# A change to a kernel

A Trainium2 kernel in raw Bass. Each change is traced through the code before it is run; then its result is given, and at the end why.

## The inputs

From the reference program:

~~~python
D_MODEL = 1024
BATCH = 1
SEQ = 1024
DEPTH = 1
DEC_BATCH = 8
DEC_SEQ = 4
PAST_LEN = 8192
PAGE_SIZE = 128
HEAD_DIM = 64
D_A = D_MODEL // 2
N_HEADS_A = D_A // HEAD_DIM
DILATED_PATTERNS = ((128, 1), (512, 4), (2048, 16))
MAX_WINDOW = max(w for w, _ in DILATED_PATTERNS)
BAND_BLOCK = 128
POOL_WINDOWS = (2, 4, 8, 16)
N_POOL_GROUPS = len(POOL_WINDOWS)
D_B = D_MODEL // 4
POOL_GROUP_DIM = D_B // N_POOL_GROUPS
POOL_BUF = max(POOL_WINDOWS) - 1
D_C = D_MODEL // 4
N_HEADS_C = D_C // HEAD_DIM
N_MEM = 256
D_MIX = D_A + D_B + D_C
D_IN = 3 * D_A + D_B + D_C
SPLITS = (D_A, 2 * D_A, 3 * D_A, 3 * D_A + D_B)
N_EXPERT_GROUPS = 4
EXPERTS_PER_GROUP = 8
TOP_K_INNER = 2
D_EXPERT = D_MODEL // 4
DN_ALPHA = (2.0 * DEPTH) ** 0.25
DN_BETA = (8.0 * DEPTH) ** -0.25
LN_EPS = 1e-5
ATTN_SCALE = HEAD_DIM ** -0.5
kernel_name = "hymba_dilated_pool_hmoe_step"
~~~

The reference program's inputs, by name, type and shape:

~~~text
x_prompt: float32 [1, 1024, 1024]
x_sample: float32 [8, 4, 1024]
cache_win_k: float32 [1, 8, 2048, 8, 64]
cache_win_v: float32 [1, 8, 2048, 8, 64]
state_pool: float32 [1, 8, 15, 256]
cache_mem_k: float32 [1, 8, 256, 4, 64]
cache_mem_v: float32 [1, 8, 256, 4, 64]
mem_prompt: float32 [1, 256, 1024]
w_in: float32 [1, 1024, 2048]
w_mem_kv: float32 [1, 1024, 512]
w_pool: float32 [1, 4, 64, 64]
pool_scale: float32 [1, 256]
w_o: float32 [1, 1024, 1024]
ln1_g: float32 [1, 1024]
ln1_b: float32 [1, 1024]
ln2_g: float32 [1, 1024]
ln2_b: float32 [1, 1024]
w_r1: float32 [1, 1024, 4]
b_r1: float32 [1, 4]
w_r2: float32 [1, 4, 1024, 8]
b_r2: float32 [1, 4, 8]
w_gate: float32 [1, 4, 8, 1024, 256]
w_up: float32 [1, 4, 8, 1024, 256]
w_down: float32 [1, 4, 8, 256, 1024]
~~~

## The kernel

This version passes the check below. Parts that the changes do not touch are left out, as marked.

~~~python
from contextlib import ExitStack
import concourse.bass as bass
import numpy as np
from concourse import mybir
F32 = mybir.dt.float32
F32R = mybir.dt.float32r
U32 = mybir.dt.uint32
ALU = mybir.AluOpType
ACT = mybir.ActivationFunctionType
AX = mybir.AxisListType
P = 128
D = 1024
KT = D // P
SEQ = 1024
DB, DT = 8, 4
SMP = DB * DT
TOK = SEQ + SMP
CH = SEQ // P + 1
# ... lines 19 to 25 left out
NG, EPG = 4, 8
NE = NG * EPG
DE = 256
ALPHA = 2.0 ** 0.25
EPS = 1e-5
QS = -(HD ** -0.5)
MASKED = 1e30
# ... lines 33 to 40 left out
CAP = 112
# ... lines 42 to 49 left out
def shape_constants():
# ... lines 51 to 70 left out
    tri = (np.arange(P)[:, None] < np.arange(P)[None, :]).astype(np.float32)
    iota = np.broadcast_to(np.arange(P), (P, P))
# ... lines 73 to 79 left out
        self.eng, self.sem, self.n = eng, sem, 0
# ... lines 81 to 84 left out
def build(nc, I, O):
    ctx = ExitStack()
    with ctx:
        def sem(name):
            return ctx.enter_context(nc.semaphore(name))
        def overlay(name, off, a, b):
            with ExitStack() as place:
                if off:
                    place.enter_context(nc.sbuf_tensor(name + "_before", [P, off], F32))
# ... lines 94 to 107 left out
        PS = ctx.enter_context(nc.psum_tensor("psum", [P, 8 * 512], F32))
        CS = ctx.enter_context(nc.sbuf_tensor("consts", [P, 4 * P + 34 + 2 * CH], F32))
        ST = ctx.enter_context(nc.sbuf_tensor("stats", [P, 420], F32))
        h1_d = nc.dram_tensor("h1_d", [TOK, D], F32, kind="Internal").ap()
        pair_d = nc.dram_tensor("pair_d", [NPAIR, D], F32, kind="Internal").ap()
        def at(off, *dims):
            n = int(np.prod(dims))
            v, = (t[:, off - lo:off - lo + n] for lo, hi, t in arenas if lo <= off and off + n <= hi)
            if len(dims) == 2:
                v = v.rearrange("p (a b) -> p a b", a=dims[0])
            elif len(dims) == 3:
                v = v.rearrange("p (a b c) -> p a b c", a=dims[0], b=dims[1])
            elif len(dims) == 4:
                v = v.rearrange("p (a b c d) -> p a b c d", a=dims[0], b=dims[1], c=dims[2])
            return v
        def bank(n):
            return PS[:, 512 * n:512 * n + 512]
        ident, tri, ones, iota = (CS[:, P * n:P * n + P] for n in range(4))
        pool_inv = CS[:, 4 * P:4 * P + 34].rearrange("p (a b) -> p a b", a=2)
        tok1 = CS[:, 4 * P + 34:4 * P + 34 + CH]
        valid = CS[:, 4 * P + 34 + CH:4 * P + 34 + 2 * CH]
# ... lines 129 to 150 left out
        SA, SBF = at(27024 + 3584, 2, DB, PB + DT), at(31120 + 3584, 2, DB, PB + DT)
        WO = at(27024, KT, D)
# ... lines 153 to 162 stand in the diff
        SIL = [at(8192 + 256 * s, DE) for s in range(2)]
        ACTV = [at(8704 + 256 * s, DE) for s in range(2)]
        AT = [at(15872 + 256 * s, 2, P) for s in range(2)]
        YS = [at(9216 + D * s, D) for s in range(2)]
        OXGT, OSIL = at(20624, KT, P), at(8192, 2, P)
        GB2 = at(0, 2, D)
        YP = [at(off, 2, D) for off in (18576, 20624, 22672, 24720, 27024, 29072, 31120, 33168, 44688)]
        RF = [at(2048 + D * c, D) for c in range(CH)]
        SPARE = at(11264, D)
        MN, DEN, RD = ST[:, 0:96], ST[:, 96:192], ST[:, 192:288]
        SMN, SDEN, SRD = ST[:, 288:291], ST[:, 291:294], ST[:, 294:297]
        BN = ST[:, 300:300 + 24].rearrange("p (c s) -> p c s", c=2)
        MV = ST[:, 330:330 + 4 * CH].rearrange("p (c s) -> p c s", c=CH)
# ... lines 176 to 179 left out
        RT = ctx.enter_context(nc.sbuf_tensor("routing", [P, 72], F32))
        FLAG = at(35300, 1).bitcast(U32)
        CNT, NB = at(35301, NE), at(35333, NE)
        EB = at(35365, BLOCKS).bitcast(U32)
        OPOS, OVAL = at(15872 + 512, 2, CH), at(15872 + 530, 2, CH, 4)
# ... lines 185 to 200 left out
        s_T, s_Td, s_Ta, s_PV, s_OB = sem("s_T"), sem("s_Td"), sem("s_Ta"), sem("s_PV"), sem("s_OB")
# ... lines 202 to 214 stand in the diff
        s_past = sem("s_past")
        s_wh, s_wl = sem("s_wh"), sem("s_wl")
# ... lines 217 to 224 left out
        o_pos, o_eb, o_oh, o_ohx, o_idx = (sem(n) for n in ("o_pos", "o_eb", "o_oh", "o_ohx", "o_idx"))
# ... lines 226 to 231 left out
        def row_sum(c):
# ... lines 233 to 235 left out
            return PS[:, 1024 * (j % 4):1024 * (j % 4) + 1024]
        def summed(eng, c):
            if c % 4:
                eng.wait_ge(s_ysum, PE_SUM.index(c) + 1)
# ... lines 240 to 246 stand in the diff
        W_G = {"q": 0, "k": 1, "v": 2, "u": 3, "m": 4}
        W_SLOT = [0, 1, 0, 1, 0]
# ... lines 249 to 257 left out
        for dest, grp, scale in ((QT, "q", QS), (KTT, "k", 1.0)):
# ... lines 259 to 308 left out
        def wo_parts(k):
            return WO[:, k, :], WOH[:, k, :], WOL[:, k, :]
        def cat_parts(c):
            return tuple(t[:, :, c * P:c * P + rows(c)] for t in (CAT, CATH, CATL))
# ... lines 313 to 350 left out
        def ring_ready(eng, e):
            n = ring_no[e]
            eng.wait_ge(s_ring[n % 2], 16 * sum(ring_dmas(f) for f in ring_user[n % 2:n + 1:2]))
# ... lines 354 to 384 left out
            k = slice(4 * half, 4 * half + 4)
            sp.dma_start(GUF[e % 4][:, k, :], I["w_gu"][e][:, k, :]).then_inc(s_gf[e % 4][half], 16)
# ... lines 387 to 399 stand in the diff
            if n >= 4:
# ... lines 401 to 410 stand in the diff
            wv = I["w_in"]
            for k in range(KT):
                sp.dma_start(XF[:, k, :], xv[:, k, :]).then_inc(s_xk[k], 16)
                sp.dma_start(WF[0][:, k, :], wv[0][:, k, :]).then_inc(s_xk[k], 16)
                if k == 1:
                    sp.dma_start(CS[:, :], I["c_small"]).then_inc(s_const, 16)
# ... lines 417 to 471 left out
            for v, n in (("ln1_g", 0), ("ln1_b", 1)):
                sp.dma_start(GB[:, n, :], I[v].unsqueeze(0).broadcast_to([P, D])).then_inc(s_gb, 16)
            sp.dma_start(WRT, I["w_r"].rearrange("(k p) e -> p k e", p=P)).then_inc(s_gb, 16)
            sp.dma_start(RT[:, 0:36], I["b_r"].unsqueeze(0).broadcast_to([P, 36])).then_inc(s_gb, 16)
            def store_h1(c):
                sp.wait_ge(s_h1, c + 1)
# ... lines 478 to 505 stand in the diff
                    load_gu(sp, e, half)
                if e >= 5:
                    sp.wait_ge(s_y, e - 4)
                    load_dn(sp, e)
# ... lines 510 to 521 left out
            for v, n in (("ln2_g", 0), ("ln2_b", 1)):
                sp.dma_start(GB2[:, n, :], I[v].unsqueeze(0).broadcast_to([P, D])).then_inc(s_gb2, 16)
# ... lines 524 to 527 left out
            for c in range(CH):
                sp.dma_start(YP[c][0:rows(c), :, :], pr[c * P:c * P + rows(c), :, :]).then_inc(s_yp[c], 16)
            for c in range(CH):
                sp.wait_ge(s_fo, c + 1)
                sp.dma_start(O["y"][c * P:c * P + rows(c), :], RF[c][0:rows(c), :]).then_inc(s_out, 16)
# ... lines 533 to 536 left out
        def _(pe):
            def mm(out, lhsT, rhs, start, stop):
                return nc.tensor.matmul(out, lhsT, rhs, start=start, stop=stop, skip_group_check=True)
# ... lines 540 to 609 left out
            def x_step(e, u):
# ... lines 611 to 619 left out
                elif e[0] == "pool":
                    pe.wait_ge(s_pool, e[1] // 2 + 1)
                    if e[1] < 4:
                        t, hf = e[1] // 2, e[1] % 2
# ... lines 624 to 644 left out
                elif e[0] == "st":
                    _, g, hf = e
# ... lines 647 to 689 left out
            for u in range(NU):
# ... lines 691 to 695 left out
                        values(n - 1)
                for e in extra[u]:
# ... lines 698 to 717 stand in the diff
                for hf in range(2):
                    if c >= 1:
                        pe.wait_ge(s_hte, 2 * (c - 1) + hf + 1)
                    for j in range(4):
                        k = 4 * hf + j
                        last = nc.tensor.transpose(bank(4 + hf)[:, j * P:j * P + m], H1[0:m, c, k * P:k * P + P], ident[0:m, 0:m])
                    last.then_inc(s_ht, 1)
            def router(c):
# ... lines 726 to 753 stand in the diff
                    pe.wait_ge(s_xl, 2 * e)
                for hf in range(2):
                    for j in range(4):
                        k = 4 * hf + j
                        last = nc.tensor.transpose(bank(hf)[:, j * P:j * P + CAP], XG[e % 5][0:CAP, k * P:k * P + P], ident[0:CAP, 0:CAP])
# ... lines 759 to 780 left out
            def down(e):
                pe.wait_ge(s_at, e + 1)
                pe.wait_ge(s_wd[e % 5], 16 * (e // 5 + 1))
                for n in range(2):
                    if e:
                        pe.wait_ge(s_yd, 2 * (e - 1) + n + 1)
                    for f in range(2):
                        last = mm(bank(4 + n)[0:CAP, :], AT[e % 2][:, f, 0:CAP], WD[e % 5][:, f, 512 * n:512 * n + 512], f == 0, f == 1)
# ... lines 789 to 794 stand in the diff
                    gather_transposes(e + 1)
                if e:
# ... lines 797 to 799 left out
            with overflow(pe):
                pe.wait_ge(s_yd, 2 * NE)
# ... lines 802 to 808 stand in the diff
                            k = 4 * hf + j
                            last = nc.tensor.transpose(bank(hf)[:, j * P:j * P + P], XG[0][:, k * P:k * P + P], ident)
# ... lines 811 to 836 left out
        def _(act):
            for j in range(splits_of[1][-1] + 1):
                rounded_part(act, j)
            for n in range(1, NPROJ, 2):
                act.wait_ge(s_proj, n + 1)
                proj_out(n, lambda to, src: nc.scalar.activation(to, src, ACT.Copy, scale=proj[n][4])).then_inc(s_pe_a, 1)
# ... lines 843 to 859 left out
            def x_act(e):
                if e in (("ss", 3), ("ss", 7)):
                    g = e[1] // 4
                    act.wait_ge(s_smin, g + 1)
                    nc.scalar.activation(SS[:, g, 0:NK + SMP], SS[:, g, 0:NK + SMP], ACT.Exp, scale=-1.0,
                                         bias=SMN[:, g:g + 1], accum_out=SDEN[:, g:g + 1]).then_inc(s_sexp, 1)
                if e == ("ms",):
                    act.wait_ge(s_smin, 3)
                    nc.scalar.activation(PMS, bank(xbank[e])[:, 0:N_MEM], ACT.Exp, scale=-1.0,
                                         bias=SMN[:, 2:3], accum_out=SDEN[:, 2:3]).then_inc(s_sexp, 1)
            def o_out(u):
# ... lines 871 to 874 left out
                nc.scalar.copy(CAT[:, hp + (0 if kind == "w" else 6), i * P:i * P + P], bank(6 + u % 2)[:, 0:P]).then_inc(s_OB, 1)
            exps(0, 0)
            exps(0, 1)
            for u in range(NU):
# ... lines 879 to 892 left out
                for k in WO_SPLIT_AT.get(u, ()):
# ... lines 894 to 897 left out
                    nc.scalar.copy(high, full).then_inc(s_hi, 1)
            o_out(NU - 1)
            def cat_rounded(c):
                act.wait_ge(s_OB, NU)
                act.wait_ge(s_xe, len(xlist))
                full, high, _ = cat_parts(c)
                nc.scalar.copy(high, full).then_inc(s_hi, 1)
            cat_rounded(0)
            cat_rounded(1)
            def h1t_copy(c):
# ... lines 908 to 933 stand in the diff
                for q in range(4):
# ... lines 935 to 937 left out
                    nc.scalar.copy(GUH[e % 2][:, k, :], GUF[e % 4][:, k, :]).then_inc(s_wh, 1)
            def tokens_rounded(e):
                for hf in range(2):
                    act.wait_ge(s_tp, e * 2 + (hf + 1))
                    if e >= 2:
                        act.wait_ge(s_gu, 2 * (e - 1))
                    nc.scalar.copy(XGH[e % 2][:, 4 * hf:4 * hf + 4, :],
                                   bank(hf).rearrange("p (j n) -> p j n", j=4)[:, :, 0:CAP]).then_inc(s_xh, 1)
            def silu(e):
# ... lines 947 to 949 left out
                nc.scalar.activation(SIL[e % 2][0:CAP, :], bank(2 + e % 2)[0:CAP, 0:DE], ACT.Silu).then_inc(s_sil, 1)
            def active_out(e):
                act.wait_ge(s_tt, e + 1)
                if e >= 2:
# ... lines 954 to 961 stand in the diff
                    active_out(e - 1)
# ... lines 963 to 968 left out
            with overflow(act):
                with act.Fori(0, BLOCKS) as b:
                    for hf in range(2):
                        act.wait_ge(o_tp, b * 2 + (hf + 1))
                        nc.scalar.copy(OXGT[:, 4 * hf:4 * hf + 4, :], bank(hf).rearrange("p (j n) -> p j n", j=4)).then_inc(o_xgt, 1)
# ... lines 974 to 977 left out
            for c in range(CH):
                m = rows(c)
                r, mu, sq, std = row_sum(c)[0:m, :], MV2[0:m, c, 0:1], MV2[0:m, c, 1:2], MV2[0:m, c, 2:3]
# ... lines 981 to 983 left out
                nc.scalar.activation(SPARE[0:m, :], r, ACT.Identity, scale=-1.0 / D, accum_out=mu).then_inc(s_mean2, 1)
                act.wait_ge(s_mean2, c + 1)
                nc.scalar.activation(SPARE[0:m, :], r, ACT.Square, bias=mu, accum_out=sq).then_inc(s_sq2, 1)
                act.wait_ge(s_sq2, c + 1)
                nc.scalar.activation(std, sq, ACT.Sqrt, scale=ALPHA ** 2 / 4 / D, bias=EPSC[0:m, :]).then_inc(s_std2, 1)
        @block.vector
        def _(dve):
# ... lines 991 to 1066 left out
            def normalised(c):
                m = rows(c)
                r, out, mu, std = row_sum(c)[0:m, :], RF[c][0:m, :], MV2[0:m, c, 0:1], MV2[0:m, c, 2:3]
# ... lines 1070 to 1078 left out
            def x_out(e):
# ... lines 1080 to 1084 left out
                elif e[0] == "pool":
                    if e[1] < 4:
                        t, hf = e[1] // 2, e[1] % 2
# ... lines 1088 to 1105 left out
                elif e[0] == "st":
                    _, g, hf = e
# ... lines 1108 to 1151 left out
            for u in range(NU):
# ... lines 1153 to 1172 left out
                for k in WO_SPLIT_AT.get(u, ()):
                    full, high, low = wo_parts(k)
                    dve.wait_ge(s_hi, len(splits) + k + 1)
                    V_.tensor_tensor(low, full, high.bitcast(F32), ALU.subtract).then_inc(s_lo, 1)
            def cat_rest(c):
                full, high, low = cat_parts(c)
                dve.wait_ge(s_hi, len(splits) + KT + c + 1)
# ... lines 1180 to 1285 stand in the diff
                    k = slice(2 * q, 2 * q + 2)
                    V_.tensor_tensor(GUL[e % 4][:, k, :], GUF[e % 4][:, k, :], GUH[e % 2][:, k, :].bitcast(F32), ALU.subtract).then_inc(s_wl, 1)
            def tokens_rest(e):
                for hf in range(2):
                    dve.wait_ge(s_xh, e * 2 + (hf + 1))
                    V_.tensor_tensor(XGL[e % 2][:, 4 * hf:4 * hf + 4, :], bank(hf).rearrange("p (j n) -> p j n", j=4)[:, :, 0:CAP],
                                     XGH[e % 2][:, 4 * hf:4 * hf + 4, :].bitcast(F32), ALU.subtract).then_inc(s_xl, 1)
            def active(e):
# ... lines 1294 to 1296 left out
                V_.tensor_tensor(ACTV[e % 2][0:CAP, :], SIL[e % 2][0:CAP, :], bank(2 + e % 2)[0:CAP, DE:2 * DE], ALU.mult).then_inc(s_av, 1)
            def y_out(e):
                dve.wait_ge(s_y, e + 1)
                if e >= 2:
                    dve.wait_ge(s_ys[e % 2], 16 * (e // 2))
                for n in range(2):
# ... lines 1303 to 1311 stand in the diff
                    weights_rest(e + 1)
                active(e)
# ... lines 1314 to 1317 left out
            with overflow(dve):
# ... lines 1319 to 1321 left out
                def ostep(ins):
                    n_o[0] += 1
                    ins.then_inc(o_pos, 1)
                    dve.wait_ge(o_pos, n_o[0])
# ... lines 1326 to 1333 left out
                ostep(V_.tensor_tensor(OTMP, OPRE[1].unsqueeze(1).broadcast_to([P, BLOCKS, NE]),
                                       iota[:, 0:BLOCKS].unsqueeze(2).broadcast_to([P, BLOCKS, NE]), ALU.is_le))
                ostep(V_.tensor_reduce(RX[:, 0, 0:BLOCKS] if BLOCKS <= NE else RX.rearrange("p c e -> p (c e)")[:, 0:BLOCKS], OTMP, AX.X, ALU.add))
                ostep(V_.tensor_scalar(EB, RX.rearrange("p c e -> p (c e)")[:, 0:BLOCKS], float(NE - 1), None, ALU.min))
                dve.sem_inc(o_eb, 1)
                dve.sem_inc(o_free, 1)
                ostep(V_.tensor_tensor(OPRE[0], OPRE[1], NB, ALU.subtract))
# ... lines 1341 to 1350 stand in the diff
                    ostep(V_.tensor_tensor(OVAL[:, k, :, 2], (v1, v2)[k], valid, ALU.mult))
                    ostep(V_.memset(OVAL[:, k, :, 3], 0.0))
                per_block = 5
                with dve.Fori(0, BLOCKS) as b:
# ... lines 1355 to 1357 left out
                    dve.wait_ge(o_free, b + 1)
                    bstep(V_.tensor_scalar(OPOS, OPOS, float(CAP), None, ALU.subtract), 1)
# ... lines 1360 to 1366 stand in the diff
                    bstep(V_.scalar_tensor_tensor(OPRE[0][:, 0:2], OLF[:, 0:2], -1.0, OPRE[0][:, 0:2], ALU.add, ALU.add), 4)
                    bstep(V_.tensor_copy(OLI, OPRE[0][:, 0:2]), 5)
                    dve.sem_inc(o_idx, 1)
                    dve.wait_ge(o_sil, b + 1)
                    V_.tensor_tensor(AT[0].rearrange("p a n -> p (a n)"), OSIL.rearrange("p a n -> p (a n)"),
                                     bank(2)[:, 256:512], ALU.mult).then_inc(o_at, 1)
                    dve.wait_ge(o_y, b + 1)
                    for n in range(2):
                        h = slice(512 * n, 512 * n + 512)
                        V_.scalar_tensor_tensor(YS[0][:, h], bank(4 + n), OLF[:, 2:3], XG[0][:, h], ALU.mult, ALU.add).then_inc(o_yd, 1)
# ... lines 1377 to 1380 left out
            def own_sum(c):
                dve.wait_ge(s_yp[c], 16)
                y = YP[c][0:rows(c)]
                V_.tensor_tensor(y[:, 0, :], y[:, 0, :], y[:, 1, :], ALU.add).then_inc(s_vsum, 1)
# ... lines 1385 to 1390 left out
        def _(pool):
# ... lines 1392 to 1415 left out
            pool.sem_inc(s_sum, 1)
            sums(US, SA, SBF, PB + DT, sample_ap)
            pool.sem_inc(s_sum, 1)
            pool.wait_ge(s_mix, CH)
# ... lines 1420 to 1423 left out
            pool.wait_ge(s_idx, 1)
            pool.wait_ge(s_h1d, 16 * CH)
            def await_(sem_, count):
                pool.wait_ge(sem_, count)
                pool.sem_inc(s_past, 1)
# ... lines 1429 to 1435 left out
            await_(s_idx, 1)
# ... lines 1437 to 1441 left out
            await_(s_zero, 2)
            gather(2)
# ... lines 1444 to 1449 stand in the diff
            await_(s_yd, 2 * NE)
            scatter(NE - 1)
            with overflow(pool):
                with pool.Fori(0, BLOCKS) as b:
                    await_(o_idx, b + 1)
                    G.indirect_dma_start(XG[0], None, h1_d, bass.IndirectOffsetOnAxis(ap=OLI[:, 0:1], axis=0),
                                         bounds_check=last_token, oob_is_err=False).then_inc(o_g, 16)
                    await_(o_yd, b * 2 + 2)
# ... lines 1458 to 1460 left out
                    pool.sem_inc(o_free, 1)
# ... lines 1462 to 1494 left out
def kernel(**inputs):
# ... lines 1496 to 1499 left out
    ins = {n: nc.dram_tensor(n, a.shape, F32, kind="ExternalInput").ap() for n, a in arrays.items()}
# ... lines 1501 to 1504 left out
~~~

## The check

Each version is built for the chip and then run in the instruction-level simulator with its race detector on. The run must end, and the outputs must be finite and agree with the reference within bounds. A version can fail by a data race, a semaphore race, a deadlock, NaN or inf, wrong values, a read of memory that it has not written, or a refusal by the build. The simulator fills memory that was never written with NaN and refuses most reads of bytes that still belong to an earlier tile. The race detector takes semaphore waits and drains, with what follows from them, as order. Queue order serves between TensorE's matmuls and transposes, except in the row-tile case below; on another engine it does not order a compute instruction's write after an earlier compute instruction's read, whatever the distance. It also counts as data races, when nothing orders them, two engines on one PSUM bank and 32-partition quadrant, reads included; two matmuls from different row tiles of one tiling mode into one bank and quadrant; and two Pool instructions in which different Q7 cores both read or both write the same 16 partitions, the cores being counted from each operand's start partition. A wait on an engine's compute instruction covers its earlier compute instructions. Most reads of SBUF or PSUM bytes last written under another tensor's name are refused, padding included.

## Change 1, to the kernel above

~~~diff
--- before.py
+++ after.py
@@ -153,10 +153,8 @@
         H1 = at(35472, CH, D)
         GB = at(44688, 2, D)
         XR = [at(46736 + D * s, D) for s in range(2)]
-        RB = [at(48784 + D * s, D) for s in range(2)]
-        H1T = [at(50832, KT, P), at(16896, KT, P)]
-        WRT = at(17920, KT, 36)
-        LG = at(13600, CH, 36)
+        H1T = at(50832, KT, P)
+        WRT = at(16896, KT, 36)
         GUF = [at(x, KT, 2 * DE) for x in GU_AT]
         WD = [at(x, 2, D) for x in (11264, 44688, 46736, 48784, 41616)]
         XG = [at(x, D) for x in (31120, 32144, 50832, 35472, 36496)]
@@ -202,13 +200,14 @@
         s_xp, s_xe, s_sexp, s_smin, s_srd = sem("s_xp"), sem("s_xe"), sem("s_sexp"), sem("s_smin"), sem("s_srd")
         s_dve, s_pl = sem("s_dve"), sem("s_pl")
         s_wo = [sem(f"s_wo{i}") for i in range(2)]
-        s_gb, s_mix, s_r = sem("s_gb"), sem("s_mix"), sem("s_r")
+        s_gb, s_mix, s_r, s_mv, s_t = (sem(n) for n in ("s_gb", "s_mix", "s_r", "s_mv", "s_t"))
         s_x = [sem(f"s_x{i}") for i in range(2)]
-        s_std, s_nrm, s_z, s_h1 = sem("s_std"), sem("s_nrm"), sem("s_z"), sem("s_h1")
+        s_std, s_h1 = sem("s_std"), sem("s_h1")
         s_ht, s_hte, s_rt = sem("s_ht"), sem("s_hte"), sem("s_rt")
         s_h1d = sem("s_h1d")
         s_M, s_rank, s_oh, s_ohx, s_idx = sem("s_M"), sem("s_rank"), sem("s_oh"), sem("s_ohx"), sem("s_idx")
         s_rx, s_ra = sem("s_rx"), sem("s_ra")
+        s_pair, s_flag, s_gv, s_gs = (sem(n) for n in ("s_pair", "s_flag", "s_gv", "s_gs"))
         s_gf = [[sem(f"s_gf{i}_{h}") for h in range(2)] for i in range(4)]
         s_wd = [sem(f"s_wd{i}") for i in range(5)]
         s_gx = [sem(f"s_gx{i}") for i in range(5)]
@@ -240,7 +239,7 @@
             else:
                 eng.wait_ge(s_vsum, c // 4 + 1)
         def overflow(eng):
-            eng.wait_ge(s_idx, 1)
+            eng.wait_ge(s_flag, 1)
             return eng.If(eng.value_load(FLAG[0:1, 0:1], min_val=0, max_val=1) > 0)
         def rows(c):
             return P if c < CH - 1 else SMP
@@ -387,13 +386,18 @@
         def load_dn(sp, e):
             sp.dma_start(WD[e % 5], I["w_down"][e]).then_inc(s_wd[e % 5], 16)
         R0 = 13600 + 324
-        RM, RMP = at(R0, CH, NE), at(R0 + 288, CH, NE)
-        RE = [at(R0 + 576, CH, NE), at(R0 + 864, CH, NE)]
-        RL = at(R0 + 1152, CH, NE)
-        RANK = at(17800, CH, NE)
+        RE = [at(17920 + CH * NE * k, CH, NE) for k in range(2)]
+        RVT = [at(17184 + CH * NE * k, CH, NE) for k in range(2)]
+        RVG = [at(R0 + 576 + CH * NE * k, CH, NE) for k in range(2)]
         RX = at(R0 + 1440, CH, NE)
-        RV = at(9216, 2, CH, 96)
-        OH = [at(50832 + P * s, P) for s in range(4)]
+        RM, RMP = ([ST[:, NE * n:NE * n + NE] for n in r] for r in (range(0, 2), range(2, 5)))
+        LX, RL, RS, DOWN = (ST[:, NE * n:NE * n + NE] for n in range(5, 9))
+        ONCE = at(51856, P)
+        L1 = ONCE[:, 0:CH * NG].rearrange("p (c g) -> p c g", c=CH)
+        m1, p1, v1, v2, r1, r2, W2 = (ONCE[:, CH * n:CH * n + CH] for n in range(4, 11))
+        TOPG = ONCE[:, 100:104]
+        OH = [at(48784 + P * n, P) for n in range(16)] + [at(8192 + P * n, P) for n in range(2)]
+        OOH = [at(50832 + P * s, P) for s in range(4)]
         IDX = at(34960, 3 * NE).bitcast(U32)
         IDF = at(35056, 3 * NE)
         def transposed_out(eng, copy, n):
@@ -401,10 +405,11 @@
                 eng.wait_ge(s_PV, n - 3)
             w = 2 * P * len(items[n][1])
             return copy(PTB[n % 4].rearrange("p a b -> p (a b)")[:, 0:w], bank(4 + n % 2)[:, 0:w])
-        G1W = at(35152, 12 * CH)
-        RX1 = at(35260, CH * 4)
-        W2 = G1W[:, 0:CH]
         GS = IDF[:, 2 * NE:3 * NE]
+        def logits(c):
+            return bank(6)[:, 36 * c:36 * c + 36] if c < CH - 1 else bank(3)[0:SMP, 0:36]
+        def ranks(c):
+            return bank(7)[:, NE * c:NE * c + NE] if c < CH - 1 else bank(3)[0:SMP, 64:64 + NE]
         @block.sync
         def _(sp):
             xv = I["xT"].rearrange("(k p) n -> p k n", p=P)
@@ -478,28 +483,29 @@
                 sp.dma_start(h1_d[c * P:c * P + rows(c), :], H1[0:rows(c), c, :]).then_inc(s_h1d, 16)
             for c in range(CH):
                 if c >= 2:
-                    sp.wait_ge(s_r, c - 1)
+                    sp.wait_ge(s_t, c - 1)
                 sp.dma_start(XR[c % 2][0:rows(c), :], I["x"][c * P:c * P + rows(c), :]).then_inc(s_x[c % 2], 16)
                 if COPIES_PROJ + COPIES_RING + c < len(copies):
                     copy_cache(COPIES_PROJ + COPIES_RING + c)
-                if c >= 3:
-                    store_h1(c - 3)
+                if c >= 2:
+                    store_h1(c - 2)
             sp.wait_ge(s_mix, CH)
             for half in range(2):
                 load_gu(sp, 0, half)
+            for c in range(CH - 2, CH):
+                store_h1(c)
             load_dn(sp, 0)
-            for c in range(CH - 3, CH):
-                store_h1(c)
             for e in (1, 2):
                 for half in range(2):
                     load_gu(sp, e, half)
                 load_dn(sp, e)
-            load_dn(sp, 3)
             sp.wait_ge(s_ht, 2 * CH)
             sp.wait_ge(s_h1d, 16 * CH)
             for half in range(2):
                 load_gu(sp, 3, half)
             load_dn(sp, 4)
+            sp.wait_ge(s_gs, 1)
+            load_dn(sp, 3)
             for e in range(4, NE):
                 for half in range(2):
                     sp.wait_ge(s_gu, 2 * (e - 4) + half + 1)
@@ -698,20 +704,20 @@
                     x_step(e, u)
             values(NI - 1)
             pe.wait_ge(s_OB, NU)
-            def mix(c):
-                if c >= 2:
+            def mix(c, n):
+                if n == 0 and c >= 2:
                     pe.wait_ge(s_r, c - 1)
                 m = rows(c)
                 pe.wait_ge(s_lo, len(splits) + KT + c + 1)
-                for n in range(2):
-                    o = PS[0:m, 1024 * (c % 2) + 512 * n:1024 * (c % 2) + 512 * n + 512]
-                    for k in range(KT):
-                        cat_h, cat_l = (t[:, k, :] for t in cat_parts(c)[1:])
-                        wo_h, wo_l = (t[:, 512 * n:512 * n + 512] for t in wo_parts(k)[1:])
-                        mm(o, cat_h, wo_h, k == 0, False)
-                        mm(o, cat_h, wo_l, False, False)
-                        last = mm(o, cat_l, wo_h, False, k == KT - 1)
-                last.then_inc(s_mix, 1)
+                o = PS[0:m, 1024 * (c % 2) + 512 * n:1024 * (c % 2) + 512 * n + 512]
+                for k in range(KT):
+                    cat_h, cat_l = (t[:, k, :] for t in cat_parts(c)[1:])
+                    wo_h, wo_l = (t[:, 512 * n:512 * n + 512] for t in wo_parts(k)[1:])
+                    mm(o, cat_h, wo_h, k == 0, False)
+                    mm(o, cat_h, wo_l, False, False)
+                    last = mm(o, cat_l, wo_h, False, k == KT - 1)
+                if n:
+                    last.then_inc(s_mix, 1)
             def h1_transposes(c):
                 pe.wait_ge(s_h1, c + 1)
                 m = rows(c)
@@ -726,28 +732,57 @@
                 m = rows(c)
                 if c == 0:
                     pe.wait_ge(s_gb, 64)
+                elif c < CH - 1:
+                    pe.wait_ge(s_M, c)
                 pe.wait_ge(s_hte, 2 * c + 2)
                 for k in range(KT):
-                    last = mm(bank(6)[0:m, 36 * c:36 * c + 36], H1T[c % 2][:, k, 0:m], WRT[:, k, :], k == 0, k == KT - 1)
+                    last = mm(logits(c), H1T[:, k, 0:m], WRT[:, k, :], k == 0, k == KT - 1)
                 last.then_inc(s_rt, 1)
+            def rank(c):
+                pe.wait_ge(s_M, c + 1)
+                m = rows(c)
+                if 1 <= c < CH - 1:
+                    pe.wait_ge(s_oh, 2 * c)
+                o = ranks(c)
+                mm(o, tri[0:m, 0:m], RM[c % 2][0:m, :], True, False)
+                mm(o, ones[:, 0:m], RMP[c % 3], False, True).then_inc(s_rank, 1)
+            def positions(c):
+                m = rows(c)
+                pe.wait_ge(s_oh, 2 * c + 1)
+                mm(bank(2)[:, 0:NE], OH[2 * c][0:m, :], RVT[0][0:m, c, :], c == 0, c == CH - 1)
+                pe.wait_ge(s_oh, 2 * c + 2)
+                mm(bank(2)[:, 0:2 * NE].rearrange("p (a e) -> p a e", a=2), OH[2 * c + 1][0:m, :],
+                   RVT[1][0:m, c, :].unsqueeze(1).broadcast_to([m, 2, NE]), False, c == CH - 1).then_inc(s_ohx, 1)
             for c in range(CH):
-                mix(c)
-                if c >= 1:
+                mix(c, 0)
+                if c:
                     h1_transposes(c - 1)
+                mix(c, 1)
+                if c:
+                    router(c - 1)
                 if c >= 2:
-                    router(c - 2)
+                    rank(c - 2)
+            pe.wait_ge(s_r, CH - 1)
+            for c in range(CH - 3):
+                positions(c)
             h1_transposes(CH - 1)
-            router(CH - 2)
             router(CH - 1)
-            pe.wait_ge(s_M, 1)
-            mm(bank(0)[:, 0:CH * NE], tri, RM.rearrange("p c e -> p (c e)"), True, False)
-            mm(bank(0)[:, 0:CH * NE], ones, RMP.rearrange("p c e -> p (c e)"), False, True)
-            mm(bank(0)[:, CH * NE:CH * NE + NE], ones, CNT, True, True).then_inc(s_rank, 1)
-            for n in range(2 * CH):
-                c, k = n // 2, n % 2
-                pe.wait_ge(s_oh, n + 1)
-                last = mm(bank(1)[:, 0:3 * NE], OH[n % 4], RV[:, k, c, :], n == 0, n == 2 * CH - 1)
-                last.then_inc(s_ohx, 1)
+            rank(CH - 2)
+            positions(CH - 3)
+            rank(CH - 1)
+            positions(CH - 2)
+            positions(CH - 1)
+            def gates():
+                pe.wait_ge(s_gv, 1)
+                counts = bank(7)[:, CH * NE:CH * NE + NE]
+                mm(counts, ones, RMP[(CH - 1) % 3], True, False)
+                mm(counts, ones[0:SMP, :], RM[(CH - 1) % 2][0:SMP, :], False, True)
+                for c in range(CH):
+                    m = rows(c)
+                    for k in range(2):
+                        last = mm(bank(7)[:, 320:320 + NE], OH[2 * c + k][0:m, :], RVG[k][0:m, c, :],
+                                  c == 0 and k == 0, c == CH - 1 and k == 1)
+                last.then_inc(s_gs, 1)
             def gather_transposes(e):
                 pe.wait_ge(s_gx[e % 5], 16 * (e // 5 + 1))
                 if e:
@@ -789,6 +824,7 @@
                 last.then_inc(s_y, 1)
             pe.wait_ge(s_idx, 1)
             gather_transposes(0)
+            gates()
             for e in range(NE):
                 gate_up(e)
                 if e + 1 < NE:
@@ -802,7 +838,7 @@
                 with pe.Fori(0, BLOCKS) as b:
                     for n in range(2 * CH):
                         pe.wait_ge(o_oh, b * 2 * CH + (n + 1))
-                        mm(bank(1)[:, 0:4], OH[n % 4], OVAL[:, n % 2, n // 2, :], n == 0, n == 2 * CH - 1).then_inc(o_ohx, 1)
+                        mm(bank(1)[:, 0:4], OOH[n % 4], OVAL[:, n % 2, n // 2, :], n == 0, n == 2 * CH - 1).then_inc(o_ohx, 1)
                     pe.wait_ge(o_g, b * 16 + 16)
                     for hf in range(2):
                         for j in range(4):
@@ -908,26 +944,19 @@
                 m = rows(c)
                 for hf in range(2):
                     act.wait_ge(s_ht, 2 * c + hf + 1)
-                    if c >= 2:
-                        act.wait_ge(s_rt, c - 1)
-                    nc.scalar.copy(H1T[c % 2][:, 4 * hf:4 * hf + 4, 0:m],
+                    if c >= 1:
+                        act.wait_ge(s_rt, c)
+                    nc.scalar.copy(H1T[:, 4 * hf:4 * hf + 4, 0:m],
                                    bank(4 + hf).rearrange("p (j n) -> p j n", j=4)[:, :, 0:m]).then_inc(s_hte, 1)
             for c in range(CH):
                 m = rows(c)
-                act.wait_ge(s_r, c + 1)
+                if c >= 1:
+                    h1t_copy(c - 1)
+                act.wait_ge(s_mv, c + 1)
                 nc.scalar.activation(MV[0:m, c, 2:3], MV[0:m, c, 1:2], ACT.Sqrt, bias=EPSC[0:m, :]).then_inc(s_std, 1)
-                act.wait_ge(s_nrm, c + 1)
-                nc.scalar.activation(H1[0:m, c, :], RB[c % 2][0:m, :], ACT.Identity, scale=MV[0:m, c, 2:3],
-                                     bias=MV[0:m, c, 3:4]).then_inc(s_z, 1)
                 if c + 2 < CH:
                     cat_rounded(c + 2)
-                if c >= 1:
-                    h1t_copy(c - 1)
             h1t_copy(CH - 1)
-            act.wait_ge(s_rx, 1)
-            nc.scalar.activation(RX1, RX1, ACT.Exp).then_inc(s_ra, 1)
-            act.wait_ge(s_rx, 2)
-            nc.scalar.activation(W2, W2, ACT.Exp).then_inc(s_ra, 1)
             def weights_rounded(e):
                 if e >= 2:
                     act.wait_ge(s_gu, 2 * (e - 1))
@@ -954,8 +983,11 @@
                     act.wait_ge(s_y, e - 1)
                 nc.scalar.copy(AT[e % 2][:, :, 0:CAP], bank(6)[:, 0:2 * P].rearrange("p (a n) -> p a n", a=2)[:, :, 0:CAP]).then_inc(s_at, 1)
             weights_rounded(0)
+            act.wait_ge(s_rx, 1)
+            nc.scalar.activation(L1, L1, ACT.Exp).then_inc(s_ra, 1)
+            act.wait_ge(s_rx, 2)
+            nc.scalar.activation(W2, W2, ACT.Exp).then_inc(s_ra, 1)
             weights_rounded(1)
-            act.wait_ge(s_idx, 1)
             tokens_rounded(0)
             for e in range(NE):
                 if e:
@@ -1180,106 +1212,109 @@
                 V_.tensor_tensor(low, full, high.bitcast(F32), ALU.subtract).then_inc(s_lo, 1)
             cat_rest(0)
             cat_rest(1)
-            def affine(c):
-                h = H1[0:rows(c), c, :]
-                dve.wait_ge(s_z, c + 1)
+            def first_norm(c):
+                m = rows(c)
+                x, h = XR[c % 2][0:m, :], H1[0:m, c, :]
+                mu, std = MV[0:m, c, 0:1], MV[0:m, c, 2:3]
+                dve.wait_ge(s_mix, c + 1)
+                dve.wait_ge(s_x[c % 2], 16 * (c // 2 + 1))
+                V_.scalar_tensor_tensor(x, x, ALPHA, PS[0:m, 1024 * (c % 2):1024 * (c % 2) + 1024], ALU.mult, ALU.add).then_inc(s_r, 1)
+                dve.wait_ge(s_r, c + 1)
+                for hf in range(2):
+                    last = V_.bn_stats(BN[0:m, 0, 6 * hf:6 * hf + 6], x[:, 512 * hf:512 * hf + 512])
+                step(last)
+                V_.bn_aggr(MV[0:m, c, 0:2], BN[0:m, 0, :]).then_inc(s_mv, 1)
+                dve.wait_ge(s_mv, c + 1)
                 if c == 0:
                     dve.wait_ge(s_gb, 64)
-                step(V_.tensor_tensor(h, h, GB[0:rows(c), 0, :], ALU.mult))
-                V_.tensor_tensor(h, h, GB[0:rows(c), 1, :], ALU.add).then_inc(s_h1, 1)
+                V_.scalar_tensor_tensor(h, x, mu, GB[0:m, 0, :], ALU.subtract, ALU.mult).then_inc(s_t, 1)
+                dve.wait_ge(s_std, c + 1)
+                step(V_.reciprocal(std, std))
+                dve.wait_ge(s_t, c + 1)
+                V_.scalar_tensor_tensor(h, h, std, GB[0:m, 1, :], ALU.mult, ALU.add).then_inc(s_h1, 1)
+            def chosen(c):
+                m = rows(c)
+                dve.wait_ge(s_rt, c + 1)
+                lg = logits(c)
+                top, p, a, b = (x[0:m, c:c + 1] for x in (m1, p1, v1, v2))
+                lx, rl, rs, down_, g4 = (x[0:m, :] for x in (LX, RL, RS, DOWN, TOPG))
+                first, second = (RE[k][0:m, c, :] for k in range(2))
+                step(V_.tensor_tensor_reduce(L1[0:m, c, :], lg[:, 0:NG], RT[0:m, 0:NG], 1.0, -3e38, ALU.add, ALU.max, top))
+                step(V_.tensor_tensor(lx, lg[:, NG:36], RT[0:m, NG:36], ALU.add))
+                step(V_.scalar_tensor_tensor(g4, L1[0:m, c, :], top, down_[:, 0:NG], ALU.is_equal, ALU.mult))
+                step(V_.tensor_reduce(p, g4, AX.X, ALU.max))
+                step(V_.tensor_scalar(g4, g4, p, -MASKED, ALU.is_lt, ALU.mult))
+                step(V_.tensor_tensor(rl.rearrange("p (g e) -> p g e", g=NG), lx.rearrange("p (g e) -> p g e", g=NG),
+                                      g4.unsqueeze(2).broadcast_to([m, NG, EPG]), ALU.add))
+                step(V_.tensor_reduce(a, rl, AX.X, ALU.max))
+                step(V_.scalar_tensor_tensor(rs, rl, a, down_, ALU.is_equal, ALU.mult))
+                step(V_.tensor_reduce(p, rs, AX.X, ALU.max))
+                step(V_.tensor_scalar(first, rs, p, None, ALU.is_equal))
+                step(V_.scalar_tensor_tensor(rl, first, -2.0 * MASKED, rl, ALU.mult, ALU.add))
+                step(V_.tensor_reduce(b, rl, AX.X, ALU.max))
+                step(V_.scalar_tensor_tensor(rs, rl, b, down_, ALU.is_equal, ALU.mult))
+                step(V_.tensor_reduce(p, rs, AX.X, ALU.max))
+                step(V_.tensor_scalar(second, rs, p, None, ALU.is_equal))
+                V_.tensor_tensor(RM[c % 2][0:m, :], first, second, ALU.add).then_inc(s_M, 1)
+                if c + 1 < CH:
+                    dve.wait_ge(s_M, c + 1)
+                    step(V_.tensor_tensor(RMP[(c + 1) % 3], RMP[c % 3], RM[c % 2], ALU.add))
+                for k in range(2):
+                    V_.tensor_scalar(RVT[k][0:m, c, :], RE[k][0:m, c, :], tok1[0:m, c:c + 1], None, ALU.mult)
+            def placed(c):
+                m = rows(c)
+                dve.wait_ge(s_rank, c + 1)
+                for k in range(2):
+                    step(V_.tensor_tensor_reduce((LX, RS)[k][0:m, :], RE[k][0:m, c, :], ranks(c), 1.0, 0.0,
+                                                 ALU.mult, ALU.add, (r1, r2)[k][0:m, c:c + 1]))
+                for k in range(2):
+                    V_.tensor_scalar(OH[2 * c + k][0:m, :], iota[0:m, :], (r1, r2)[k][0:m, c:c + 1], None, ALU.is_equal).then_inc(s_oh, 1)
+            step(V_.memset(ONCE, 0.0))
+            step(V_.memset(at(17920, 2 * CH * NE), 0.0))
+            step(V_.memset(RMP[0], 0.0))
+            step(V_.tensor_scalar(DOWN, iota[:, 0:NE], -1.0, float(NE), ALU.mult, ALU.add))
             for c in range(CH):
-                m = rows(c)
-                dve.wait_ge(s_mix, c + 1)
-                dve.wait_ge(s_x[c % 2], 16 * (c // 2 + 1))
-                if c >= 2:
-                    dve.wait_ge(s_z, c - 1)
-                step(V_.scalar_tensor_tensor(RB[c % 2][0:m, :], XR[c % 2][0:m, :], ALPHA,
-                                             PS[0:m, 1024 * (c % 2):1024 * (c % 2) + 1024], ALU.mult, ALU.add))
-                for hf in range(2):
-                    last = V_.bn_stats(BN[0:m, 0, 6 * hf:6 * hf + 6], RB[c % 2][0:m, 512 * hf:512 * hf + 512])
-                step(last)
-                V_.bn_aggr(MV[0:m, c, 0:2], BN[0:m, 0, :]).then_inc(s_r, 1)
-                dve.wait_ge(s_std, c + 1)
-                step(V_.reciprocal(MV[0:m, c, 2:3], MV[0:m, c, 2:3]))
-                V_.scalar_tensor_tensor(MV[0:m, c, 3:4], MV[0:m, c, 0:1], -1.0, MV[0:m, c, 2:3], ALU.mult, ALU.mult).then_inc(s_nrm, 1)
-                affine(c)
+                first_norm(c)
                 if c + 2 < CH:
                     cat_rest(c + 2)
-            step(V_.memset(LG, 0.0))
-            dve.wait_ge(s_rt, CH)
-            step(V_.tensor_copy(LG[:, 0:8, :].rearrange("p c e -> p (c e)"), bank(6)[:, 0:288]))
-            step(V_.tensor_copy(LG[0:SMP, 8, :], bank(6)[0:SMP, 288:324]))
-            dve.wait_ge(s_gb, 64)
-            step(V_.tensor_tensor(LG, LG, RT[:, 0:36].unsqueeze(1).broadcast_to([P, CH, 36]), ALU.add))
-            L1 = LG[:, :, 0:NG]
-            rx1 = RX1.rearrange("p (c e) -> p c e", c=CH)
-            m1, p1, v1, v2, r1, r2 = (G1W[:, CH * n:CH * n + CH] for n in range(1, 7))
-            g4 = [at(R0 + 1728, CH, 4), at(R0 + 1764, CH, 4)]
+                if c >= 1:
+                    chosen(c - 1)
+                if c >= 2:
+                    placed(c - 2)
+            chosen(CH - 1)
+            placed(CH - 2)
+            placed(CH - 1)
             def wide(x, n):
                 return x.unsqueeze(2).broadcast_to([P, CH, n])
-            def first_max(out, vals, top, n, scratch):
-                down_ = CS[:, 3 * P:3 * P + n].unsqueeze(1).broadcast_to([P, CH, n])
-                step(V_.tensor_reduce(top, vals, AX.X, ALU.max))
-                step(V_.tensor_tensor(scratch, vals, wide(top, n), ALU.is_equal))
-                step(V_.tensor_scalar(out, scratch, -1000.0, 1000.0, ALU.mult, ALU.add))
-                step(V_.tensor_tensor(out, out, down_, ALU.add))
-                step(V_.tensor_reduce(p1, out, AX.X, ALU.min))
-                step(V_.tensor_tensor(out, out, wide(p1, n), ALU.is_equal))
-            first_max(g4[0], L1, m1, NG, g4[1])
-            step(V_.tensor_tensor(rx1, L1, wide(m1, NG), ALU.subtract))
+            dve.wait_ge(s_ohx, CH)
+            empty, pair = RS, RL
+            step(V_.tensor_scalar(empty, bank(2)[:, 0:NE], 0.0, 1e6, ALU.is_equal, ALU.mult))
+            V_.scalar_tensor_tensor(IDX[:, 0:NE], bank(2)[:, 0:NE], -1.0, empty, ALU.add, ALU.add).then_inc(s_idx, 1)
+            step(V_.tensor_tensor(L1, L1, wide(m1, NG), ALU.subtract))
             dve.sem_inc(s_rx, 1)
-            step(V_.tensor_scalar(g4[0], g4[0], 1.0, MASKED, ALU.subtract, ALU.mult))
-            step(V_.tensor_tensor(RL.rearrange("p c (g e) -> p c g e", g=NG), LG[:, :, NG:36].rearrange("p c (g e) -> p c g e", g=NG),
-                                  g4[0].unsqueeze(3).broadcast_to([P, CH, NG, EPG]), ALU.add))
-            first_max(RE[0], RL, v1, NE, RX)
-            step(V_.tensor_scalar(RX, RE[0], -2.0 * MASKED, None, ALU.mult))
-            step(V_.tensor_tensor(RL, RL, RX, ALU.add))
-            first_max(RE[1], RL, v2, NE, RX)
-            for k in range(2):
-                step(V_.tensor_tensor(RE[k], RE[k], wide(valid, NE), ALU.mult))
-            step(V_.tensor_tensor(RM, RE[0], RE[1], ALU.add))
-            step(V_.memset(RMP[:, 0, :], 0.0))
-            for c in range(1, CH):
-                step(V_.tensor_tensor(RMP[:, c, :], RMP[:, c - 1, :], RM[:, c - 1, :], ALU.add))
-            step(V_.tensor_tensor(CNT, RMP[:, CH - 1, :], RM[:, CH - 1, :], ALU.add))
-            dve.sem_inc(s_M, 1)
             step(V_.tensor_tensor(W2, v2, v1, ALU.subtract))
             dve.sem_inc(s_rx, 1)
-            dve.wait_ge(s_ra, 1)
-            step(V_.tensor_reduce(p1, rx1, AX.X, ALU.add))
-            step(V_.reciprocal(p1, p1))
-            dve.wait_ge(s_ra, 2)
-            step(V_.tensor_scalar(v1, W2, 1.0, None, ALU.add))
-            step(V_.reciprocal(v1, v1))
-            step(V_.scalar_tensor_tensor(v1, v1, 2.0 / ALPHA, p1, ALU.mult, ALU.mult))
-            step(V_.tensor_tensor(v2, v1, W2, ALU.mult))
-            for k in range(2):
-                step(V_.tensor_tensor(RV[:, k, :, 0:NE], RE[k], wide(tok1, NE), ALU.mult))
-                step(V_.scalar_tensor_tensor(RV[:, k, :, NE:2 * NE], RE[k], float(k * TOK), RV[:, k, :, 0:NE], ALU.mult, ALU.add))
-                step(V_.tensor_tensor(RV[:, k, :, 2 * NE:3 * NE], RE[k], wide((v1, v2)[k], NE), ALU.mult))
-            dve.wait_ge(s_rank, 1)
-            for k in range(2):
-                step(V_.tensor_tensor(RX, RE[k], bank(0)[:, 0:CH * NE].rearrange("p (c e) -> p c e", c=CH), ALU.mult))
-                step(V_.tensor_reduce((r1, r2)[k], RX, AX.X, ALU.add))
-            if CAP < P:
-                for x in (r1, r2):
-                    step(V_.tensor_scalar(m1, x, float(CAP), 1e6, ALU.is_ge, ALU.mult))
-                    step(V_.tensor_tensor(x, x, m1, ALU.add))
-            for n in range(2 * CH):
-                c, k = n // 2, n % 2
-                if n >= 4:
-                    dve.wait_ge(s_ohx, n - 3)
-                V_.tensor_scalar(OH[n % 4], iota, (r1, r2)[k][:, c:c + 1], None, ALU.is_equal).then_inc(s_oh, 1)
-            step(V_.tensor_copy(RANK.rearrange("p c e -> p (c e)"), bank(0)[:, 0:CH * NE]))
-            step(V_.tensor_copy(CNT, bank(0)[:, CH * NE:CH * NE + NE]))
-            step(V_.tensor_reduce(NB[:, 0:1], CNT, AX.X, ALU.max))
-            step(V_.tensor_scalar(FLAG, NB[:, 0:1], float(CAP), None, ALU.is_gt))
-            dve.wait_ge(s_ohx, 2 * CH)
-            step(V_.tensor_copy(IDF[:, :], bank(1)[:, 0:3 * NE]))
-            step(V_.tensor_scalar(RX[:, 0:2, :].rearrange("p a b -> p (a b)"), IDF[:, 0:2 * NE], 0.0, 1e6, ALU.is_equal, ALU.mult))
-            step(V_.scalar_tensor_tensor(IDF[:, 0:2 * NE], IDF[:, 0:2 * NE], -1.0, RX[:, 0:2, :].rearrange("p a b -> p (a b)"), ALU.add, ALU.add))
-            step(V_.tensor_copy(IDX[:, 0:2 * NE], IDF[:, 0:2 * NE]))
-            dve.sem_inc(s_idx, 1)
+            step(V_.tensor_scalar(pair, bank(2)[:, NE:2 * NE], 0.0, float(TOK), ALU.is_gt, ALU.mult))
+            step(V_.scalar_tensor_tensor(pair, bank(2)[:, 0:NE], -1.0, pair, ALU.add, ALU.add))
+            V_.tensor_tensor(IDX[:, NE:2 * NE], pair, empty, ALU.add).then_inc(s_pair, 1)
+            def gate_values():
+                dve.wait_ge(s_ra, 1)
+                step(V_.tensor_reduce(p1, L1, AX.X, ALU.add))
+                step(V_.reciprocal(p1, p1))
+                dve.wait_ge(s_ra, 2)
+                step(V_.tensor_scalar(v1, W2, 1.0, None, ALU.add))
+                step(V_.reciprocal(v1, v1))
+                step(V_.scalar_tensor_tensor(v1, v1, 2.0 / ALPHA, p1, ALU.mult, ALU.mult))
+                step(V_.tensor_tensor(v2, v1, W2, ALU.mult))
+                for k in range(2):
+                    step(V_.tensor_tensor(RVG[k], RE[k], wide((v1, v2)[k], NE), ALU.mult))
+                dve.sem_inc(s_gv, 1)
+            def gates_out():
+                dve.wait_ge(s_gs, 1)
+                step(V_.tensor_copy(GS, bank(7)[:, 320:320 + NE]))
+                step(V_.tensor_copy(CNT, bank(7)[:, CH * NE:CH * NE + NE]))
+                step(V_.tensor_reduce(NB[:, 0:1], CNT, AX.X, ALU.max))
+                V_.tensor_scalar(FLAG, NB[:, 0:1], float(CAP), None, ALU.is_gt).then_inc(s_flag, 1)
             def weights_rest(e):
                 for q in range(4):
                     dve.wait_ge(s_wh, 4 * e + q + 1)
@@ -1303,9 +1338,12 @@
                     h = slice(512 * n, 512 * n + 512)
                     V_.scalar_tensor_tensor(YS[e % 2][0:CAP, h], bank(4 + n)[0:CAP, :], GS[0:CAP, e:e + 1], XG[e % 5][0:CAP, h],
                                             ALU.mult, ALU.add).then_inc(s_yd, 1)
+            gate_values()
             weights_rest(0)
             tokens_rest(0)
             for e in range(NE):
+                if e == 1:
+                    gates_out()
                 if e >= 2:
                     y_out(e - 2)
                 if e + 1 < NE:
@@ -1341,10 +1379,8 @@
                 for k in range(2):
                     ostep(V_.tensor_tensor(RX, RE[k], OPRE[0].unsqueeze(1).broadcast_to([P, CH, NE]), ALU.mult))
                     ostep(V_.tensor_reduce(m1, RX, AX.X, ALU.add))
-                    ostep(V_.tensor_tensor(RX, RE[k], RANK, ALU.mult))
-                    ostep(V_.tensor_reduce(p1, RX, AX.X, ALU.add))
-                    ostep(V_.scalar_tensor_tensor(OPOS[:, k, :], m1, float(CAP), p1, ALU.mult, ALU.add))
-                    ostep(V_.tensor_scalar(p1, p1, float(CAP), -1e6, ALU.is_lt, ALU.mult))
+                    ostep(V_.scalar_tensor_tensor(OPOS[:, k, :], m1, float(CAP), (r1, r2)[k], ALU.mult, ALU.add))
+                    ostep(V_.tensor_scalar(p1, (r1, r2)[k], float(CAP), -1e6, ALU.is_lt, ALU.mult))
                     ostep(V_.tensor_tensor(OPOS[:, k, :], OPOS[:, k, :], p1, ALU.add))
                     ostep(V_.tensor_tensor(OVAL[:, k, :, 0], tok1, valid, ALU.mult))
                     ostep(V_.scalar_tensor_tensor(OVAL[:, k, :, 1], valid, float(k * TOK), OVAL[:, k, :, 0], ALU.mult, ALU.add))
@@ -1360,7 +1396,7 @@
                     for n in range(2 * CH):
                         if n >= 4:
                             dve.wait_ge(o_ohx, b * 2 * CH + (n - 3))
-                        V_.tensor_scalar(OH[n % 4], iota, OPOS[:, n % 2, n // 2:n // 2 + 1], None, ALU.is_equal).then_inc(o_oh, 1)
+                        V_.tensor_scalar(OOH[n % 4], iota, OPOS[:, n % 2, n // 2:n // 2 + 1], None, ALU.is_equal).then_inc(o_oh, 1)
                     dve.wait_ge(o_ohx, b * 2 * CH + 2 * CH)
                     bstep(V_.tensor_copy(OLF, bank(1)[:, 0:4]), 2)
                     bstep(V_.tensor_scalar(OPRE[0][:, 0:2], OLF[:, 0:2], 0.0, 1e6, ALU.is_equal, ALU.mult), 3)
@@ -1444,6 +1480,8 @@
             for e in range(NE):
                 if e + 3 < NE:
                     gather(e + 3)
+                if e == 1:
+                    await_(s_pair, 1)
                 if e:
                     await_(s_yd, 2 * e)
                     scatter(e - 1)
~~~

### Trace

1. The diff, hunk by hunk.
- Layout: `RB` and `LG` go, `H1T` becomes one buffer at 50832, `WRT` moves to 16896.
- Semaphores: `s_mv`, `s_t`, `s_pair`, `s_flag`, `s_gv`, `s_gs` are added; `s_nrm`, `s_z` go. `overflow` waits on `s_flag`.
- Routing buffers: `RE` at 17920, `RVT` at 17184, `RVG` at 14500. `RM`, `RMP`, `LX`, `RL`, `RS`, `DOWN` sit in `ST[:, 0:288]`; `ONCE` at 51856. `OH` has 16 slots at 48784 and 2 at 8192.
- `logits(c)`: bank 6, but bank 3 columns 0:36 for c=8. `ranks(c)`: bank 7, but bank 3 columns 64:96 for c=8.
- SP: x loads wait on `s_t`; `load_dn(sp, 3)` moves behind `s_gs`.
- PE: `mix` splits by half; `router`, `rank`, `positions` (bank 2) run per chunk; `gates` uses bank 7.
- ACT: the normalising activation goes; the two `Exp` move after `weights_rounded(0)`; `act.wait_ge(s_idx, 1)` goes.
- DVE: `first_norm`, `chosen`, `placed`, `gate_values`, `gates_out`.
- The overflow path uses `OOH`, `r1`, `r2`. Pool awaits `s_pair` at e=1.

2. Does the chunk loop deadlock? CH=9. PE trip c runs mix(c,0), h1_transposes(c-1), mix(c,1), router(c-1), rank(c-2). DVE trip c runs first_norm(c), cat_rest(c+2), chosen(c-1), placed(c-2).
- router(c-1) needs `s_M >= c-1`, from chosen(c-2) in DVE trip c-1. That trip needs mix(c-1,1) and router(c-2), both in PE trip c-1.
- rank(c-2) needs `s_oh >= 2(c-2)`, from placed(c-3) in DVE trip c-1, which needs rank(c-3) in PE trip c-1.
- ACT trip c runs h1t_copy(c-1) before the `Sqrt` that first_norm(c) awaits. It needs transposes(c-1) and router(c-2), neither of which waits on first_norm(c).
- Tail: router(8), rank(7), positions(6), rank(8), positions(7), positions(8) against chosen(8), placed(7), placed(8). Each wait points backwards, so no cycle forms here.

3. Mix banks. `s_r` now fires on the instruction that reads the PSUM pair, and `pe.wait_ge(s_r, c - 1)` stands before mix(c,0). Positions into bank 2 follow `pe.wait_ge(s_r, CH - 1)`, count 8, which is first_norm(7), the last reader of banks 2 and 3. router(8) into bank 3 comes later on PE and inherits that wait.

4. Bank 6, router against chosen. chosen(c) waits on `s_rt >= c+1`; router(c+1) waits on `s_M >= c+1`, raised after both logits reads. router(8) skips that wait but writes bank 3, which chosen(7) does not touch.

5. Bank 7 and bank 3, rank against placed. rank(c) waits on `s_oh >= 2c` for c=1..7. placed(c-1) reads `ranks` in two stepped instructions before its two increments, so 2c covers them. rank(8) writes bank 3 after `s_M >= 9`, which follows chosen(8)'s reads. Whether ACT's `o_out` reads of banks 6 and 7 are done is settled by `pe.wait_ge(s_OB, NU)`.

6. `RM` and `RMP` reuse. chosen(c) overwrites `RM[c % 2]`, last read by rank(c-2). placed(c-2) comes after chosen(c-1) of the same trip, and chosen(c) is one trip later, so `dve.wait_ge(s_rank, c-1)` has passed. `RMP[(c + 1) % 3]` was also read by rank(c-2), and the same wait covers it. rank(c) reads `RMP[c % 3]`, written by a stepped add in chosen(c-1), before `s_M` reaches c+1.

7. `RVT` writes carry no increment. positions(c) waits on `s_oh >= 2c+1`, a later DVE compute instruction, and a wait on an engine's compute instruction covers its earlier compute instructions.

8. Accumulation in bank 2. Only positions(0)'s first matmul has start, over all four quadrants. The second matmul adds onto columns 0:32 and overwrites columns 32:64, whose bits are clear. The Trainium skill, page "PSUM — Partial Sum Buffer", gives this as a working idiom: `first_mm` only on the first matmul in the bank. Nothing else starts in bank 2 before `s_ohx >= 9`. The moving operand is a step-0 broadcast; the Trainium skill does not say whether TensorE accepts it, so a refusal stays open.

9. `gates` in bank 7. `counts` (columns 288:320) finishes before the start at column 320 clears bits only, and the data stays. `s_gv` follows placed(8) on DVE. gates_out waits on `s_gs`. Any later writers of bank 7 in the expert loop would stand in lines left out.

10. Bank 2 after routing. DVE's last read is the stepped `pair` add, later than the `s_idx` increment. gate_up(0) writes `bank(2 + e % 2)`; its waits are left out. DVE's `weights_rest(0)` and `tokens_rest(0)` raise `s_wl` and `s_xl` after that read.

11. Same-engine hazards on DVE.
- `LX`, `RS`: placed's stepped reduces finish before the next chosen writes them.
- placed writes `r1` column c, and the unstepped `OH` instructions read the same column; each column is written once.
- In first_norm, `h` is rewritten after `dve.wait_ge(s_t, c + 1)`, and `std` is stepped. `BN` is rewritten after `s_mv` was awaited.
- `RM[c % 2]` is written without a step but awaited through `s_M`; for c=8 DVE does not read it.
- `empty` and `pair` are last read by the unstepped `IDX` writes. Any later writer of those `ST` columns lies in omitted lines.
- `GS` is written in gates_out and read by y_out(0) at e=2, after the steps.

12. SBUF overlaps, in words.
- `RVG` spans 14500–15076; `WD[3]` is at 48784 over the `OH` slots 48784–50832, loaded after `s_gs`. `WD[0]` at 11264–13312 touches neither.
- `OH[16]`, `OH[17]` at 8192–8448 are `SIL[0]`. silu(0) follows gate_up(0), which PE issues after `gates`, so a wait on gate_up covers the reads.
- `H1T` 50832–51856 is `XG[2]`; `gather(2)` follows `await_(s_idx, 1)`.
- `WD[2]` at 46736–48784 covers `XR`, and `WD[1]` at 44688 covers `GB`. Both loads follow `store_h1(8)`, which waits on `s_h1 >= 9`, the last instruction of first_norm(8).
- `ONCE` at 51856 and the memset of 17920–18496 run before the chunk loop. What occupied these bytes, and `RVT`, `OH`, in attention, and the values of `GU_AT` and the arena bounds, are left out.

13. Written before read. For c=8 only rows 0:32 are written. `L1`, `m1`, `v1`, `v2` and `RE` are zeroed by the two memsets, giving exp(0), p1=1/4 and `RVG` zero on the other rows, all finite. `RVT` and `OH` are read on rows 0:m only.

14. Removed waits. `tokens_rounded(0)` waits on `s_tp`, behind PE's `s_idx` wait. The clamp at CAP goes: ranks 112..127 now fill slot rows beyond `0:CAP`; the gather lines are left out. `s_flag` rises at e=1, before any `overflow`. PE's `gates` needs `s_gv`, which needs ACT's `Exp`, behind `weights_rounded(0)`, whose load is issued after `s_mix >= 9` only. SP's `s_gs` wait blocks only experts 3 and later.

15. Forecast. No printed line shows an unordered access, a cycle or an unwritten read. The riskiest new access is router(c+1) writing bank 6 while chosen(c) reads it, closed by `pe.wait_ge(s_M, c)`. The remaining risks are the broadcast matmul operand and overlaps in omitted lines. A pass is expected.

Verdict before the run: it passes the check (chance of passing: 66 in 100).

### Result

The version passed the check. It also gave the right result on a Trainium2 chip.

## Why change 1 passed

A near version failed with a data race:

~~~text
PsumBankConflict: PSUM bank conflict (core 0): PE WRITE(psum) and the earlier DVE READ(psum) both use PSUM bank 6, partitions 0-31, and nothing orders them: the earlier instruction is DVE instruction #556 and engine PE is only synchronized with DVE instructions through #552.
Prior Instruction I-8485 : DVE TensorTensor wait:S[s_dve]>=28 out=[dt.float32@stats_set+160:[[420, 128], [1, 32]]] in=[dt.float32@psum_set+3076:[[4096, 128], [1, 32]], dt.float32@routing_set+4:[[72, 128], [1, 32]]] op=AluOpType.add  update:S[s_dve]++1
[cut]
~~~

From that version to this one (the hunks that bear on the fault; 2 others are left out):

~~~diff
--- before.py
+++ after.py
@@ -407,4 +407,8 @@
             return copy(PTB[n % 4].rearrange("p a b -> p (a b)")[:, 0:w], bank(4 + n % 2)[:, 0:w])
         GS = IDF[:, 2 * NE:3 * NE]
+        def logits(c):
+            return bank(6)[:, 36 * c:36 * c + 36] if c < CH - 1 else bank(3)[0:SMP, 0:36]
+        def ranks(c):
+            return bank(7)[:, NE * c:NE * c + NE] if c < CH - 1 else bank(3)[0:SMP, 64:64 + NE]
         @block.sync
         def _(sp):
@@ -729,12 +733,16 @@
                 if c == 0:
                     pe.wait_ge(s_gb, 64)
+                elif c < CH - 1:
+                    pe.wait_ge(s_M, c)
                 pe.wait_ge(s_hte, 2 * c + 2)
                 for k in range(KT):
-                    last = mm(bank(6)[0:m, 36 * c:36 * c + 36], H1T[:, k, 0:m], WRT[:, k, :], k == 0, k == KT - 1)
+                    last = mm(logits(c), H1T[:, k, 0:m], WRT[:, k, :], k == 0, k == KT - 1)
                 last.then_inc(s_rt, 1)
             def rank(c):
                 pe.wait_ge(s_M, c + 1)
                 m = rows(c)
-                o = bank(7)[0:m, NE * c:NE * c + NE]
+                if 1 <= c < CH - 1:
+                    pe.wait_ge(s_oh, 2 * c)
+                o = ranks(c)
                 mm(o, tri[0:m, 0:m], RM[c % 2][0:m, :], True, False)
                 mm(o, ones[:, 0:m], RMP[c % 3], False, True).then_inc(s_rank, 1)
@@ -755,4 +763,5 @@
                 if c >= 2:
                     rank(c - 2)
+            pe.wait_ge(s_r, CH - 1)
             for c in range(CH - 3):
                 positions(c)
@@ -1227,5 +1236,5 @@
                 m = rows(c)
                 dve.wait_ge(s_rt, c + 1)
-                lg = bank(6)[0:m, 36 * c:36 * c + 36]
+                lg = logits(c)
                 top, p, a, b = (x[0:m, c:c + 1] for x in (m1, p1, v1, v2))
                 lx, rl, rs, down_, g4 = (x[0:m, :] for x in (LX, RL, RS, DOWN, TOPG))
~~~

The change moves routing into the chunk loop, so `router(c)` writes bank 6 while VectorE may still read the previous chunk's logits from it. The columns differ (`36 * c`), but the bank and quadrant are shared. The rule comes from the check, and the Trainium skill, page "PSUM — Partial Sum Buffer", agrees: two engines on one bank and quadrant collide even at different addresses.

`pe.wait_ge(s_M, c)` closes it. `chosen(c-1)` makes its two PSUM reads first and raises `s_M` to c many steps later. Chunk 8 skips the wait because `logits(8)` lies in bank 3, freed by `pe.wait_ge(s_r, CH - 1)`.

The near version lacks that wait. Its message names I-8485, which reads `psum_set+3076`, that is 6·512+4: bank 6, column 4, chunk 0's `lg[:, NG:36]`. It adds `routing_set+4` and writes `stats_set+160`, which is `LX` (32·5). This is the second step of `chosen(0)`. The writer's line is cut off. Of the printed bank 6 writes, `router(1)` is the one that fits: `router(0)` precedes the read through `s_rt`, and `router(2)` stands behind `s_h1 >= 3`, which VectorE raises after `chosen(0)`. The one wait in `router(1)`, `s_hte >= 4`, reaches VectorE no further than `s_h1 >= 2`, the end of `first_norm(1)`, which VectorE issues before `chosen(0)`.

`pe.wait_ge(s_oh, 2 * c)` in `rank` guards bank 7 the same way; dropping it alone was not run.

The trace in hindsight. Step 4 decided it, and step 15 named the same pair and the closing line `pe.wait_ge(s_M, c)`. The pass settles step 8's doubt: the step-0 broadcast moving operand was accepted, and the chip gave the right result. It also settles that the check found no race or foreign read in the places left open because lines were left out: step 9 (later bank 7 writers), step 10 (`gate_up` waits), step 11 (later `ST` writers), step 12 (earlier occupants, `GU_AT`) and step 14 (gather lines).

To carry over. When a change pipelines per-chunk matmul outputs into different columns of one PSUM bank while VectorE reads the previous chunk there, check that each matmul waits on an increment that follows that read; disjoint columns in one bank and quadrant do not separate the two engines.
